# A change to a kernel

A Trainium2 kernel in raw Bass. Each change is traced through the code before it is run; then its result is given, and at the end why.

## The inputs

From the reference program:

~~~python
D_MODEL = 2048
BATCH = 1
SEQ = 512
DEPTH = 1
A_HEADS = 8
A_HEAD_DIM = 64
A_WIDTH = A_HEADS * 2 * A_HEAD_DIM
B_HEADS = 8
B_HEAD_DIM = 128
B_WIDTH = B_HEADS * B_HEAD_DIM
B_GROUPS = ((128, 1), (512, 4), (2048, 16))
C_WIDTH = 1024
C_CONV = 3
N_BRANCH = 3
Q_BLOCK = 128
N_ALIBI = A_HEADS + len(B_GROUPS) * B_HEADS
RMS_EPS = 1e-6
SPLIT_SIZES = ([A_WIDTH] * 4
               + [B_WIDTH] * (3 * len(B_GROUPS))
               + [B_WIDTH]
               + [C_WIDTH] * 4
               + [N_BRANCH * D_MODEL])
N_IN = int(sum(SPLIT_SIZES))
SPLIT_POINTS = [int(v) for v in np.cumsum(SPLIT_SIZES)[:-1]]
kernel_name = "hybrid_diffattn_dilated_shortconv_gated_merge"
_drawn_inputs = setup_inputs
def setup_inputs(seed: int = 0) -> dict:
    key = jax.random.key(seed)
    ks = jax.random.split(key, 16)
    f32 = jnp.float32
    nrm = lambda k, shape, s: (jax.random.normal(k, shape, f32) * s).astype(f32)
    return {
        "x": nrm(ks[0], (BATCH, SEQ, D_MODEL), 1.0),
        "norm_g": 1.0 + nrm(ks[1], (DEPTH, D_MODEL), 0.02),
        "w_in": nrm(ks[2], (DEPTH, D_MODEL, N_IN), D_MODEL ** -0.5),
        "gate_b": nrm(ks[3], (DEPTH, N_BRANCH * D_MODEL), 0.02),
        "lambda_q1": nrm(ks[4], (DEPTH, A_HEAD_DIM), 0.1),
        "lambda_k1": nrm(ks[5], (DEPTH, A_HEAD_DIM), 0.1),
        "lambda_q2": nrm(ks[6], (DEPTH, A_HEAD_DIM), 0.1),
        "lambda_k2": nrm(ks[7], (DEPTH, A_HEAD_DIM), 0.1),
        "subln_g": 1.0 + nrm(ks[8], (DEPTH, 2 * A_HEAD_DIM), 0.02),
        "conv_w": nrm(ks[9], (DEPTH, C_CONV, C_WIDTH), C_CONV ** -0.5),
        "w_branch_a": nrm(ks[10], (DEPTH, A_WIDTH, D_MODEL), A_WIDTH ** -0.5),
        "w_branch_b": nrm(ks[11], (DEPTH, B_WIDTH, D_MODEL), B_WIDTH ** -0.5),
        "w_branch_c": nrm(ks[12], (DEPTH, C_WIDTH, D_MODEL), C_WIDTH ** -0.5),
        "w_out": nrm(ks[13], (DEPTH, D_MODEL, D_MODEL), D_MODEL ** -0.5),
        "final_g": 1.0 + nrm(ks[14], (D_MODEL,), 0.02),
    }
def setup_inputs(seed=0):
    import zlib
    import numpy as np
    out = dict(_drawn_inputs(seed))
    spreads = {}
    factors = {'norm_g': 3.526,
     'gate_b': 8.0,
     'lambda_q1': 2.884,
     'lambda_k1': 7.938,
     'lambda_q2': 8.0,
     'lambda_k2': 3.275,
     'subln_g': 8.0,
     'final_g': 2.784}
    for name, (base, spread) in spreads.items():
        noise = np.random.default_rng([zlib.crc32(name.encode()), seed]).standard_normal(out[name].shape)
        drawn = base * np.exp(spread * noise) if base else spread * noise
        out[name] = __import__('jax').numpy.asarray(drawn.astype(out[name].dtype))
    for name, factor in factors.items():
        out[name] = (out[name] * factor).astype(out[name].dtype)
    return out
~~~

## The kernel

This version passes the check below. Parts that the changes do not touch are left out, as marked.

~~~python
import math
from contextlib import ExitStack
from dataclasses import dataclass
import concourse.bass as bass
from concourse import mybir
P = 128
D = 2048
T = 512
KT = D // P
# ... lines 10 to 16 stand in the diff
EPS = 1e-6
FAR = 1e30
HIGH = 3e38
SCALE_A = 64 ** -0.5
SCALE_B = 128 ** -0.5
C_MA, C_M0, C_M12, C_MASK = 0, 512, 512 + 515, 1283
C_ID, C_ONE, C_END = 0, 128, 256
# ... lines 24 to 35 stand in the diff
R_B = R_G + (QUADS_G - QUADS_V) * STEPS
R_O = R_B + QUADS_B * STEPS_B
X_V = UNITS_V
X_H = X_V + 8 * (QUADS_V - 1)
# ... lines 40 to 46 left out
W11, W12, W21, W22 = range(4)
P1, P5, P6, P2, P7, P3, P4 = range(PRODUCTS)
ORDER_B = [P1, P2, P6, P5, P7, P3, P4]
ON_X, ON_Z, ON_Y = range(3)
CHAIN = [ON_X, ON_Z, ON_X, ON_Y, ON_X, ON_Z, ON_X]
# ... lines 52 to 56 left out
SLOT = {0: 0, 3: 0, 1: 1, 2: 1}
# ... lines 58 to 65 stand in the diff
ADD_3, ADD_2, ADD_4 = (0, 1, 3, 4), (5, 7, 8, 9), (12, 13, 15, 16)
@dataclass
class Head:
# ... lines 69 to 73 left out
    def slot(self, t):
        return (R_H + NHU1 * self.k + t) % RING
    def bank(self, b):
# ... lines 77 to 85 stand in the diff
def fixed(n):
# ... lines 87 to 89 left out
def first_unit(q):
    if q == 0:
        return 0
    return UNITS_V + STEPS * (q - 1) if q < QUADS_V else R_G + STEPS * (q - QUADS_V)
# ... lines 94 to 118 left out
TURN_SPLIT = [0, 1, 2, 3, 4, 6, 8, 10]
TURN_COPY = [5, 7, 9, 11]
def turns_freed(i, idx):
    back = (idx - 2) % TURNS
    kind = TURN_COPY if back in TURN_COPY else TURN_SPLIT
# ... lines 124 to 129 left out
def program(nc, wst, wg, ws, x_t, x_tok, cols_d, rows_d, lam_d, const_d, mask_d, out_d):
    f32, f32r = mybir.dt.float32, mybir.dt.float32r
    ALU, ACT, AX = mybir.AluOpType, mybir.ActivationFunctionType, mybir.AxisListType
    c_dram = nc.dram_tensor("c_dram", (QUADS_C, T // P, P, D // 2), f32, kind="Internal").ap()
# ... lines 134 to 139 stand in the diff
            return lambda name, shape, dt=f32: c.enter_context(nc.sbuf_tensor(name, shape, dt))
        def sem(name):
            return ctx.enter_context(nc.semaphore(name))
# ... lines 143 to 147 left out
        rcol, nrcol = sb("rcol", [P, T // P]), sb("nrcol", [P, T // P])
# ... lines 149 to 153 left out
        w_hi = [sb(f"w_hi{i}", [P, HU], f32r) for i in range(RING)]
        w_lo = [sb(f"w_lo{i}", [P, HU], f32r) for i in range(RING)]
# ... lines 156 to 218 left out
        pb = [ctx.enter_context(nc.psum_tensor(f"proj{i}", [P, T], f32)) for i in range(RING)]
        sc_ps = [ctx.enter_context(nc.psum_tensor(f"sc_ps{i}", [P, T], f32)) for i in range(2)]
        tr_ps = [ctx.enter_context(nc.psum_tensor(f"tr_ps{i}", [P, T], f32)) for i in range(2)]
        o_ps = ctx.enter_context(nc.psum_tensor("o_ps", [P, T], f32))
# ... lines 223 to 229 left out
        t1, t2, t4 = [[part(tb, n) for n in at] for at in ((0, 1), (3, 2), (4, 5))]
        t3 = b12
        f1, f2, f4 = [part(tb_f, n) for n in (1, 2, 5)]
# ... lines 233 to 240 left out
        operands_y = [{p: quarter_of(*home) for p, home in homes.items()} for homes in (homes_1, homes_2, homes_1)]
# ... lines 242 to 254 left out
        operands_o = [o11, o_t1, o_t2, o21, o_t3, o22, o_t4]
# ... lines 256 to 259 left out
        parts = [rows[:, C * n:C * (n + 1)] for n in range(4)]
        pairs = [sc_ps, tr_ps, [o_ps, pb[0]], [pb[1], pb[2]]]
# ... lines 262 to 268 stand in the diff
        x_in = [sem(f"x_in{i}") for i in range(len(X_LOADS))]
        res_in = [sem(f"res_in{i}") for i in range(4)]
        raw_in = [sem(f"raw_in{i}") for i in range(RING)]
        k1_in = [sem(f"k1_in{i}") for i in range(NU)]
# ... lines 273 to 275 left out
        osum_in, osum_done, osum_stored = sem("osum_in"), sem("osum_done"), sem("osum_stored")
        y_stored = [sem(f"y_stored{b}") for b in range(3)]
        g_stored = [sem(f"g_stored{b}") for b in range(8)]
        out_stored = sem("out_stored")
        hi_done, lo_done, pe_used = sem("hi_done"), sem("lo_done"), sem("pe_used")
        evac_done = sem("evac_done")
# ... lines 282 to 290 left out
        t_ready, t_free, tg_free = sem("t_ready"), sem("t_free"), sem("tg_free")
        o_ready, o_free = sem("o_ready"), sem("o_free")
        bias_begun, biased, exp_done, p_ready = sem("bias_begun"), sem("biased"), sem("exp_done"), sem("p_ready")
# ... lines 294 to 296 left out
        b_saved, b_back = sem("b_saved"), sem("b_back")
# ... lines 298 to 303 stand in the diff
        sum_done, got, gate_done = sem("sum_done"), sem("got"), sem("gate_done")
# ... lines 305 to 312 left out
        dve_step = sem("dve_step")
# ... lines 314 to 483 left out
        def _(pe):
            pe.sem_inc(pe_used, RING)
            def three(out, w_h, w_l, a_h, a_l, first, last, shared=False):
                nc.tensor.matmul(out, w_h, a_h, start=first, stop=False, skip_group_check=shared)
                nc.tensor.matmul(out, w_h, a_l, start=False, stop=False, skip_group_check=shared)
                return nc.tensor.matmul(out, w_l, a_h, start=False, stop=last, skip_group_check=shared)
# ... lines 490 to 495 left out
            def scaled(i, b):
                pe.wait_ge(evac_done, NBLK1 * i + (RING + ENTRY[b] + 1))
# ... lines 498 to 504 left out
            def scores_a(i, q):
                n = P * (q + 1)
                scaled(i, AK)
                pe.wait_ge(biased, 8 * i + (q + 1))
                for step, (q_part, k_part) in enumerate(((qk_hi, qk_hi), (qk_hi, qk_lo), (qk_lo, qk_hi))):
                    for m in range(2):
                        rows, qs = slice(64 * m, 64 * m + 64), slice(P * q, P * q + P)
                        end = nc.tensor.matmul(sc_ps[m][:, 0:n], q_part[AQ][rows, qs], k_part[AK][rows, 0:n],
                                               start=step == 0, stop=step == 2)
                end.then_inc(s_ready, 1)
# ... lines 515 to 520 left out
            def probs_a(i, q):
                pe.wait_ge(p_ready, 8 * i + (q + 1))
                turn(i, q, [pr[:, n * P:(n + 1) * P] for n in range(q + 1)])
            def values_a(i):
                pe.wait_ge(t_free, len(TURN_SPLIT) * i + (1 + 4))
                pe.wait_ge(vl_done, 2 * i + 1)
                pe.wait_ge(o_free, 2 * i + 1)
                for n in range(4):
                    end = three(o_ps[:, n * P:T], v_hi[:, n, :], v_lo[:, n, :], pt_a[0][:, n, n * P:T],
                                pt_a[1][:, n, n * P:T], n == 0, n == 3)
                end.then_inc(o_ready, 1)
# ... lines 532 to 546 left out
            def probs_b(i, c):
                pe.wait_ge(p_ready, 8 * i + (5 + c))
                turn(i, TURN_P[c], [pr[:, n * P:(n + 1) * P] for n in range(4)])
                turn(i, TURN_P[c] + 1, [pr[:, n * P:(n + 1) * P] for n in range(4, 6)])
# ... lines 551 to 585 left out
            def plain_quad():
                for n in range(UNITS_V):
# ... lines 588 to 590 left out
                        pe.wait_ge(lam_read, 1)
# ... lines 592 to 603 stand in the diff
                        token_sums()
            def blocks(h):
                i, fresh, last = h.i, h.j is None and h.k == 0, h.j is None and h.k == HEADS - 1
                for w in range(Q0, NBLK1):
# ... lines 608 to 613 left out
                    if w == Q0:
                        if fresh:
                            pe.wait_ge(got, evicted(QUADS_V - 1, 6, 1))
                        turn_block(h, AQ)
                    if w == K0:
# ... lines 619 to 628 stand in the diff
                        scores_b(i - 1, w)
                    if w < 5 and not fresh:
                        probs_b(i - 1, w - 1)
                    if w == Q0 and not fresh:
                        pe.wait_ge(evac_done, NBLK1 * i + (ENTRY[AK] + 1))
# ... lines 634 to 652 stand in the diff
                    if h:
# ... lines 654 to 662 left out
            def product(r, operand, banks, p, free=None, after=None, nu=NU):
                hi, lo = operand
                for u in range(nu):
# ... lines 666 to 674 left out
                    end.then_inc(pe_used, 1)
                    if after:
# ... lines 677 to 683 stand in the diff
                if q == QUADS_V + 1 and p == P1:
# ... lines 685 to 692 left out
            def between_g(q, p):
                def after(u):
                    n = NU * p + u
                    if q == 1 and n == 9:
# ... lines 697 to 705 stand in the diff
                            values_b(HEADS - 1)
                    h, at = divmod(STEPS * (q - QUADS_V) + n - TAIL, TAIL_STEP)
# ... lines 708 to 758 left out
            for qb in range(QUADS_B):
# ... lines 760 to 766 stand in the diff
                    if (p, u) in ((P1, 0), (P1, 1), (P5, 1)):
                        turn_merged(5, {(P1, 0): 3, (P1, 1): 1, (P5, 1): 2}[p, u])
# ... lines 769 to 779 left out
            def last_product(r, operand, banks, free):
                hi, lo = operand
                for s, u in LAST_ORDER:
# ... lines 783 to 793 left out
                    elif u == NU - 1:
                        end.then_inc(first_block, 1)
            for q in range(QUADS_O):
                for p in range(PRODUCTS):
# ... lines 798 to 806 stand in the diff
# ... lines 807 to 843 left out
            def load_sums(m):
                act.wait_ge(osum_stored, 16 * m + 16)
                act.dma_start(ssum[:, :, :], ws[bass.ds(m, 1), :, :, :].rearrange("o t p q -> p (o t) q")).then_inc(osum_in, 16)
            def store_sums(m):
                act.wait_ge(osum_done, m + 1)
                act.dma_start(s_dram[bass.ds(m, 1), :, :, :].rearrange("o t p q -> p (o t) q"), ssum[:, :, :]).then_inc(osum_stored, 16)
# ... lines 850 to 886 left out
            def high_turn(h, b):
                act.wait_ge(a_turned, 2 * h.i + (TURNED.index(b) + 1))
                nc.scalar.activation(qk_hi[b][:, :], pb[h.bank(b)][:, :], ACT.Copy).then_inc(a_hi, 1)
# ... lines 890 to 897 stand in the diff
            def turned_a(i, q):
                turned(i, q, pt_a[0][:, 0:q + 1, q * P:(q + 1) * P], q + 1)
            def turned_b(i, c):
                turned(i, TURN_P[c], pt_b[0][:, :, c, :], 4)
                act.wait_ge(t_ready, TURNS * i + (TURN_P[c] + 2))
                nc.scalar.activation(pt_g[:, :, c, :], tr_ps[1][:, 0:2 * P].rearrange("p (n q) -> p n q", n=2),
                                     ACT.Copy).then_inc(tg_free, 1)
            def exps_a(i, q):
                exps(i, q, sc, [(m * T, m * T + P * (q + 1)) for m in range(2)])
            def exps_b(i, c):
                exps(i, 4 + c, sc, [(0, 6 * P)])
            def load_v(i, n, tile, ready, classes):
                src = c_dram[n, :, :, :].rearrange("s p q -> (s p) q")[:, bass.ds(P * i, P)]
                src = src.rearrange("(b c) q -> b c q", c=4) if classes else src.rearrange("(s p) q -> p s q", s=4)
                act.dma_start(tile[:, :, :], src).then_inc(ready, 16)
            def load_mask(i, lo, hi, ready):
                act.dma_start(masks[:, lo:hi], mask_d[bass.ds(i, 1), :, lo:hi].rearrange("o p q -> p (o q)")).then_inc(ready, 16)
            def high_v(tile):
                nc.scalar.activation(v_hi[:, :, :], tile[:, :, :], ACT.Copy).then_inc(vh_done, 1)
            def squares_o(i):
                act.wait_ge(silu_done, 2 * i + 1)
                act.wait_ge(o_ready, 2 * i + 1)
                nc.scalar.activation(sq_a[:, :], o_ps[:, :], ACT.Square)
                nc.scalar.activation(sq_hi[:, :], o_ps[:, :], ACT.Square).then_inc(sq_ready, 1)
# ... lines 922 to 925 left out
            def head(h):
                i, fresh, last = h.i, h.j is None and h.k == 0, h.j is None and h.k == HEADS - 1
                def split(t):
                    if last and t >= NHU1 - RING:
                        hi_g(QUADS_V, t - (NHU1 - RING))
                    else:
                        split_1(h, t)
                    m = h.sums(t, LOAD_AT)
                    if m is not None:
                        load_sums(m)
                    m = h.sums(t, SAVE_AT)
                    if m is not None:
                        store_sums(m)
                for w in range(Q0, NBLK1):
# ... lines 940 to 947 left out
                    if last and w == 6:
# ... lines 949 to 957 stand in the diff
                    if w == 4:
# ... lines 959 to 965 stand in the diff
                        load_v(i, Q_V, v_b, vb_in, False)
# ... lines 967 to 972 stand in the diff
                            store_y(i - 1, 1, y_b)
                        for g in (1, 2):
# ... lines 975 to 983 stand in the diff
                        high_v(v_a)
                    if w == 3 and not fresh:
                        act.wait_ge(vb_in, 16 * i)
                        act.wait_ge(o_ready, 2 * i - 1)
# ... lines 988 to 992 left out
                    if w == 3:
                        for b in SPLIT:
# ... lines 995 to 1014 stand in the diff
                for s in range(2):
                    act.wait_ge(got, evicted(q, LAST_OF[d], s))
                    if q < QUADS_C:
# ... lines 1018 to 1024 stand in the diff
                        act.wait_ge(got, evicted(q, LAST_OF[d], s))
                    else:
                        to = g_dram[b, 2 * (d % 2) + s, :, C * cg:C * (cg + 1)]
                        act.wait_ge(gate_done, 8 * (q - QUADS_C) + 2 * GATE_ORDER.index(d) + s + 1)
# ... lines 1029 to 1035 stand in the diff
                if n - 1 in TANH_AT:
# ... lines 1037 to 1062 left out
            for q in range(1, QUADS_V):
                for n in range(STEPS):
# ... lines 1065 to 1067 left out
                    if q == 1 and n == 5:
                        act.wait_ge(got, 8)
                        store_plain(1)
                    if q == 1 and n == 6:
                        comb_high(3, t3[0], f3, (comb_sum, 3))
# ... lines 1073 to 1078 stand in the diff
                        load_qa(0)
# ... lines 1080 to 1126 left out
            for q in range(QUADS_V, QUADS_G):
                for n in range(RING if q == QUADS_V else 0, STEPS):
                    hi_g(q, n)
                    h, at = divmod(STEPS * (q - QUADS_V) + n - TAIL, TAIL_STEP)
                    if 0 <= h < HEADS:
# ... lines 1132 to 1144 stand in the diff
                            act.wait_ge(o_free, 2 * HEADS + 1)
# ... lines 1146 to 1158 left out
            def first_of(qb, p):
# ... lines 1160 to 1165 left out
                elif qb:
                    act.wait_ge(m_got, gated(qb - 1, {P1: 3, P6: 2}[p], 1))
                elif p == P1:
# ... lines 1169 to 1175 stand in the diff
                pair = qb % 2
# ... lines 1177 to 1265 left out
        def _(dve):
            steps = {"base": 0, "n": 0, "i": 0, "per": 0}
            def link(ins):
                steps["n"] += 1
                ins.then_inc(dve_step, 1)
                done = steps["base"] + steps["n"]
                dve.wait_ge(dve_step, steps["per"] * steps["i"] + done if steps["per"] else done)
# ... lines 1273 to 1310 left out
                ins.then_inc(sum_done, 1)
# ... lines 1312 to 1323 stand in the diff
                tt(w_lo[slot][:, :], raw[x][:, :], w_hi[slot][:, :].bitcast(f32), ALU.subtract).then_inc(lo_done, 1)
# ... lines 1325 to 1390 left out
            def combine_h(w):
                if w == 3:
                    dve.wait_ge(osum_stored, 16 * SUMMED + 16)
                if 3 <= w < 6:
# ... lines 1395 to 1403 stand in the diff
                i, bank = h.i, pb[h.bank(w)]
                if h.j is None and h.k == 0 and w == Q0:
                    dve.wait_ge(rstd_set, 1)
                dve.wait_ge(pe_used, NHU1 * i + (R_H + 2 * (w - Q0) + 2 + RING))
                if w in classed:
                    ins = tt(as_class(blk[w][:, :]), by_class(bank[:, :]), by_class(rstd[:, :]), ALU.mult)
# ... lines 1410 to 1421 stand in the diff
                    end = ttr(sc_a[:, m, 0:n], masks[:, C_MA + T - n:C_MA + T], sc_ps[m][:, 0:n], -SCALE_A, HIGH,
                              ALU.add, ALU.min, nmax[:, m:m + 1])
                end.then_inc(biased, 1)
            def norm_a(i, q):
                n = P * (q + 1)
                dve.wait_ge(exp_done, 8 * i + (q + 1))
                link(nc.vector.reciprocal(rsum[:, :], sums[:, :]))
                link(tt(rsum[:, 1:2], rsum[:, 1:2], lam_col[:, :], ALU.mult))
                link(ts(tmp_a[:, 0:n], sc_a[:, 1, 0:n], rsum[:, 1:2], None, ALU.mult))
                stt(pr[:, 0:n], sc_a[:, 0, 0:n], rsum[:, 0:1], tmp_a[:, 0:n], ALU.mult, ALU.subtract).then_inc(p_ready, 1)
            def low_turn(h, b):
                dve.wait_ge(a_hi, 2 * h.i + (TURNED.index(b) + 1))
# ... lines 1434 to 1442 stand in the diff
                link(ttr(sc[:, 0:T], masks[:, m0:m0 + T], sc_ps[0][:, :], -SCALE_B, HIGH, ALU.add, ALU.min, low[:, 0:1]))
# ... lines 1444 to 1446 left out
            def norm_b(i, c):
                dve.wait_ge(exp_done, 8 * i + (5 + c))
                link(nc.vector.reciprocal(rsum[:, 0:1], sums[:, 0:1]))
                ts(pr[:, :], sc[:, 0:6 * P], rsum[:, 0:1], None, ALU.mult).then_inc(p_ready, 1)
# ... lines 1451 to 1466 left out
            def turned_a(i, q):
                turned(i, q, *[t[:, 0:q + 1, q * P:(q + 1) * P] for t in pt_a], q + 1)
            def turned_b(i, c):
                turned(i, TURN_P[c], *[t[:, :, c, :] for t in pt_b], 4)
                dve.wait_ge(t_ready, TURNS * i + (TURN_P[c] + 2))
# ... lines 1472 to 1474 left out
            def inverse_a(i):
                dve.wait_ge(sd_ready, i + 1)
                link(nc.vector.reciprocal(inv_a[:, :], inv_a[:, :]))
            def norm_o(i):
                stt(o_a[:, :], o_ps[:, :], gsub[:, :], inv_a[:, :], ALU.mult, ALU.mult).then_inc(o_free, 1)
# ... lines 1480 to 1483 left out
            def low_squares(i):
                dve.wait_ge(sq_ready, i + 1)
                tt(sq_lo[:, :], sq_a[:, :], sq_hi[:, :].bitcast(f32), ALU.subtract).then_inc(sq_split, 1)
            def head(h):
                i, fresh, last = h.i, h.j is None and h.k == 0, h.j is None and h.k == HEADS - 1
                def split(t):
                    if last and t >= NHU1 - RING:
                        lo_g(QUADS_V, t - (NHU1 - RING))
                    else:
                        split_1(h, t)
                    m = h.sums(t, SUM_AT)
                    if m is not None:
                        sum_units(m)
                for w in range(Q0, NBLK1):
# ... lines 1498 to 1511 stand in the diff
                        low_turn(h, AK)
                    if last:
                        combine_h(w)
                    if w == 4 and not fresh:
                        low_v(2 * i, v_b)
                        inverse_a(i - 1)
                        norm_o(i - 1)
                    if w == 5 and not fresh:
                        join_a(i - 1)
# ... lines 1521 to 1557 stand in the diff
                if p == 0 and q >= QUADS_C:
                    dve.wait_ge(brow_in, 16 * (q - QUADS_C + 1))
# ... lines 1560 to 1596 left out
            def tail(h, at):
# ... lines 1598 to 1615 left out
                if at == 17:
                    dve.wait_ge(c_vt, h + 1)
# ... lines 1618 to 1624 stand in the diff
                        add_units(kind, q, at.index(n))
# ... lines 1626 to 1655 left out
            for q in range(1, QUADS_V):
                for n in range(STEPS):
# ... lines 1658 to 1664 left out
                    if q == 1:
# ... lines 1666 to 1671 left out
                        if n == 12:
# ... lines 1673 to 1678 stand in the diff
                        take_g(q, EVICT_AT[n])
# ... lines 1680 to 1691 left out
            for q in range(QUADS_V, QUADS_G):
                for n in range(RING if q == QUADS_V else 0, STEPS):
# ... lines 1694 to 1697 left out
                    if q > QUADS_V:
                        if n == 2:
                            take_g(q - 1, 6)
# ... lines 1701 to 1715 stand in the diff
                            turned_b(HEADS - 1, 3)
# ... lines 1717 to 1734 left out
                    if q == QUADS_G - 1:
                        if n in (16, 17, 20, 24):
                            sum_y(0, (P5, P6, P7, P4)[(16, 17, 20, 24).index(n)])
                        if n in (18, 19, 25, 27):
                            low_y(0, (18, 19, 25, 27).index(n))
# ... lines 1740 to 1746 stand in the diff
# ... lines 1747 to 1816 left out
            def take_o(q, p, blocks=(0, 1)):
# ... lines 1818 to 1824 left out
                for s in blocks:
                    if not first:
# ... lines 1827 to 1833 stand in the diff
                for s in blocks:
                    dve.wait_ge(sq_done, 8 * q + 2 * SQ_ORDER.index(d) + s + 1)
# ... lines 1836 to 1919 left out
def kernel(**inputs):
# ... lines 1921 to 1945 left out
    w_in = get("w_in")[0]
# ... lines 1947 to 1956 stand in the diff
# ... lines 1957 to 1966 left out
    ws = np.concatenate([quarters(w).transpose(0, 2, 1, 3, 4).reshape(-1, 4, P, HU)
                         for w in [get(f"w_branch_{x}")[0] for x in "abc"] + [get("w_out")[0], w_quads[:, QUADS_V * D // 2:(QUADS_V + 1) * D // 2]]])
# ... lines 1969 to 1984 left out
~~~

## The check

Each version is built for the chip and then run in the instruction-level simulator with its race detector on. The run must end, and the outputs must be finite and agree with the reference within bounds. A version can fail by a data race, a semaphore race, a deadlock, NaN or inf, wrong values, a read of memory that it has not written, or a refusal by the build. The simulator fills memory that was never written with NaN and refuses most reads of bytes that still belong to an earlier tile.

## Change 1, to the kernel above

~~~diff
--- before.py
+++ after.py
@@ -10,7 +10,7 @@
 HEADS = 8
 HU = 8 * P
 RING = 3
-NBLK1, NHU1 = 10, 16
+NBLK1, NHU1 = 9, 14
 W1 = HEADS * NHU1
 H, C = T // 2, 512
 LAM_INIT = 0.8 - 0.6 * math.exp(-0.3 * 0)
@@ -24,12 +24,13 @@
 S_G, S_SUB, S_CONV = 0, 16, 17
 S_END = 41
 TO_LINE, TO_LINE_1 = 24, 8
-AQ, AK, Q0, K0, Q1, K1, Q2, K2, AZ, BZ = range(NBLK1)
+AQ, AK, Q0, K0, Q1, K1, Q2, K2, BZ = range(NBLK1)
+AZ = NBLK1
 ENTRY = {AQ: 0, Q0: 1, AK: 2, K0: 3} | {b: b for b in range(Q1, NBLK1)}
 PRODUCTS, STEPS = 7, 28
 UNITS_V = 16
-QUADS_V, QUADS_C, QUADS_G, QUADS_O = 6, 10, 16, 2
-Q_AQ, Q_V = 1, 3
+QUADS_V, QUADS_C, QUADS_G, QUADS_O = 7, 11, 17, 2
+Q_AQ, Q_A, Q_V = 1, 3, 4
 QUADS_B, STEPS_B, NU = 6, 14, 4
 R_H = UNITS_V + (QUADS_V - 1) * STEPS
 R_G = R_H + W1
@@ -58,8 +59,9 @@
 GATED = [0, 3, 1, 2]
 Y_AT = {0: [7, 9, 10, 11], 2: [9, 10, 11, 13]}
 LOAD_AT, SUM_AT, SAVE_AT = 0, 2, 3
-SUMS_FIRST = (0, 4, 8, 12)
-SUMS_LOOP = (2, 6, 12, 16, 20, 24, 28, 34, 40, 44)
+SUMS_QUAD, SUM_QUAD_AT = 9, (13, 14, 15, 16)
+SUMS_FIRST = (0, 4, 8)
+SUMS_LOOP = (0, 4, 8, 12, 16, 20, 24, 28, 32, 36)
 TAIL, TAIL_STEP = STEPS * (QUADS_C - QUADS_V) + 8, 20
 LAST_ORDER = [(0, 0), (1, 0), (0, 1), (0, 2), (0, 3), (1, 1), (1, 2), (1, 3)]
 R1, R3, R2, R4 = range(4)
@@ -77,9 +79,9 @@
         return (NBLK1 * self.k + ENTRY[b]) % RING
     def sums(self, t, at):
         if self.j is None:
-            return SUMS_FIRST.index(t - at) if self.k == 0 and t - at in SUMS_FIRST else None
+            return 1 + SUMS_FIRST.index(t - at) if self.k == 0 and t - at in SUMS_FIRST else None
         n = NHU1 * (self.k - 1) + t - at
-        return len(SUMS_LOOP) * self.j + (len(SUMS_FIRST) + SUMS_LOOP.index(n)) if n in SUMS_LOOP else None
+        return len(SUMS_LOOP) * self.j + (1 + len(SUMS_FIRST) + SUMS_LOOP.index(n)) if n in SUMS_LOOP else None
     def loads(self, t):
         n = (X_H + NHU1 * self.k + t) // RING + 1
         return n if self.j is None else NHU1 * self.j + n
@@ -134,6 +136,7 @@
     b_dram = nc.dram_tensor("b_dram", (2, P, 8, H), f32, kind="Internal").ap()
     y_dram = nc.dram_tensor("y_dram", (3 * HEADS, P, T), f32, kind="Internal").ap()
     g_dram = nc.dram_tensor("g_dram", (3, 4, P, D), f32, kind="Internal").ap()
+    z_dram = nc.dram_tensor("z_dram", (HEADS, P, T), f32, kind="Internal").ap()
     s_dram = nc.dram_tensor("s_dram", (SUMMED, 4, P, HU), f32, kind="Internal").ap()
     with ExitStack() as ctx:
         def sb_in(c):
@@ -262,7 +265,7 @@
         def banks_g(q, p):
             if q == QUADS_V:
                 return {ON_X: [pb[2], pb[1]], ON_Z: sc_ps, ON_Y: pairs[2]}[CHAIN[p]]
-            return pairs[(q + CHAIN[p]) % 3]
+            return pairs[(q - QUADS_V + CHAIN[p]) % 3]
         plain = [[sc_ps[0], sc_ps[1], tr_ps[0], tr_ps[1]], [pb[1], pb[2], o_ps, pb[0]]]
         cols_in, lam_ones_in, ident_in = sem("cols_in"), sem("lam_ones_in"), sem("ident_in")
         mask_a_in, mask_b_in = sem("mask_a_in"), sem("mask_b_in")
@@ -298,6 +301,7 @@
         qa_in = {b: sem(f"qa_in{b}") for b in TURNED}
         a_turned, a_hi = sem("a_turned"), sem("a_hi")
         sq_summed = sem("sq_summed")
+        za_in, z_scaled = sem("za_in"), sem("z_scaled")
         va_in, vb_in, vg_in, vh_done, vl_done = sem("va_in"), sem("vb_in"), sem("vg_in"), sem("vh_done"), sem("vl_done")
         c_in, c_th, c_silu, c_v, c_u = sem("c_in"), sem("c_th"), sem("c_silu"), sem("c_v"), sem("c_u")
         c_vt, c_ut, c_y = sem("c_vt"), sem("c_ut"), sem("c_y")
@@ -592,12 +596,12 @@
                     pe.wait_ge(lo_done, n + 1)
                     slot = n % RING
                     for kk in range(2):
-                        k, cs = 2 * u + kk, slice(C * kk, C * (kk + 1))
+                        k = 2 * u + kk
                         if half == 0:
                             pe.wait_ge(xl_done, k + 1)
                         for b in range(4):
-                            ts = slice(P * b, P * (b + 1))
-                            end = three(plain[half][b][:, :], act_hi[:, k, ts], act_lo[:, k, ts], w_hi[slot][:, cs], w_lo[slot][:, cs],
+                            ws = slice(C * kk + P * b, C * kk + P * (b + 1))
+                            end = three(plain[half][b][:, :], w_hi[slot][:, ws], w_lo[slot][:, ws], act_hi[:, k, :], act_lo[:, k, :],
                                         k == 0, k == KT - 1)
                     end.then_inc(pe_used, 1)
                     if n == 6:
@@ -619,10 +623,12 @@
                         if not fresh:
                             pe.wait_ge(sd_ready, i)
                         turn_block(h, AK)
-                    if last and w == 9:
-                        values_a(i)
-                        probs_b(i, 0)
-                        scores_b(i, 1)
+                    if 4 <= w < 8:
+                        scores_a(i, w - 4)
+                    if w == BZ:
+                        scores_b(i, 0)
+                    if 5 <= w < 9:
+                        probs_a(i, w - 5)
                     pe.wait_ge(lo_done, NHU1 * i + (R_H + t + 2))
                     multiply(h.bank(w), h.slot(t + 1), act_hi, act_lo, 8, False, True)
                     if w < 4 and not fresh:
@@ -634,19 +640,10 @@
                         squares_a(i - 1, pb[h.bank(AK)])
                     if w == 5 and not fresh:
                         values_b(i - 1)
-                    if 4 <= w < 8:
-                        scores_a(i, w - 4)
-                    if 5 <= w < 9:
-                        probs_a(i, w - 5)
-                    if w == 8:
-                        scores_b(i, 0)
-                    if w == 9:
-                        if last:
-                            scores_b(i, 2)
-                        else:
-                            values_a(i)
-                            scores_b(i, 1)
-                            probs_b(i, 0)
+                    if w == BZ:
+                        values_a(i)
+                        scores_b(i, 1)
+                        probs_b(i, 0)
             def turn_tail(h, at):
                 if at == 6:
                     pe.wait_ge(c_v, h + 1)
@@ -677,7 +674,7 @@
                         after(u)
             def free_g(q, p):
                 if q == 1 and p in (P1, P5, P2):
-                    return got, [{P1: 4, P5: 6, P2: 2}[p]] * 2
+                    return got, [{P1: 2, P5: 4, P2: 6}[p]] * 2
                 if q == QUADS_V and p in (P1, P5, P2):
                     return {P1: (evac_done, [NBLK1 * HEADS + RING] * 2), P5: (biased, [8 * HEADS + 1] * 2),
                             P2: (o_free, [2 * HEADS + 1] * 2)}[p]
@@ -697,9 +694,10 @@
                         root_row()
                     if q == QUADS_V:
                         if n == 1:
-                            scaled(HEADS - 1, AZ)
+                            scaled(HEADS - 1, Q2)
                             squares_a(HEADS - 1, pb[0])
-                            scores_b(HEADS - 1, 3)
+                        if n in (1, 3):
+                            scores_b(HEADS - 1, (n + 3) // 2)
                         if n in (1, 3, 5):
                             probs_b(HEADS - 1, (n + 1) // 2)
                         if n == 7:
@@ -760,7 +758,7 @@
                 for i, p in enumerate(ORDER_B):
                     if qb % 2 == 0:
                         pe.wait_ge(ylo_done, 7 * (qb // 2) + i + 1)
-                    product(R_B + STEPS_B * qb + 2 * i, operands_y[qb // 2][p], pairs[(QUADS_G + qb + CHAIN[p]) % 3], p,
+                    product(R_B + STEPS_B * qb + 2 * i, operands_y[qb // 2][p], pairs[(QUADS_G - QUADS_V + qb + CHAIN[p]) % 3], p,
                             free_b(qb, p), turns_b(qb, 2 * i), 2)
             def turns_o(p):
                 def after(u):
@@ -798,9 +796,9 @@
                     if q == 0:
                         pe.wait_ge(comb_lo, 9 + p)
                     if q == QUADS_O - 1 and p == P4:
-                        last_product(R_O + STEPS * q + NU * p, operands_o[p], pairs[(QUADS_G + QUADS_B + q + CHAIN[p]) % 3], free_o(q, p))
+                        last_product(R_O + STEPS * q + NU * p, operands_o[p], pairs[(QUADS_G - QUADS_V + QUADS_B + q + CHAIN[p]) % 3], free_o(q, p))
                         continue
-                    product(R_O + STEPS * q + NU * p, operands_o[p], pairs[(QUADS_G + QUADS_B + q + CHAIN[p]) % 3], p, free_o(q, p),
+                    product(R_O + STEPS * q + NU * p, operands_o[p], pairs[(QUADS_G - QUADS_V + QUADS_B + q + CHAIN[p]) % 3], p, free_o(q, p),
                             turns_o(p) if q == 0 and p in (P1, P5) else None)
         @block.scalar
         def _(act):
@@ -890,8 +888,13 @@
             def load_qa(i):
                 for n, b in enumerate(TURNED):
                     load_v(i, Q_AQ + n, qa[b], qa_in[b], False)
+            def load_z(i):
+                act.dma_start(z_a[:, :], z_dram[bass.ds(i, 1), :, :].rearrange("o p q -> p (o q)")).then_inc(za_in, 16)
             def tanh_half(i, w):
-                act.wait_ge(evac_done, NBLK1 * i + (RING + ENTRY[w] + 1))
+                if w == AZ:
+                    act.wait_ge(z_scaled, i + 1)
+                else:
+                    act.wait_ge(evac_done, NBLK1 * i + (RING + ENTRY[w] + 1))
                 nc.scalar.activation(th[:, :], blk[w][:, :], ACT.Tanh, scale=0.5).then_inc(th_ready, 1)
             def store_y(i, b, tile):
                 act.dma_start(y_dram[bass.ds(i + HEADS * b, 1), :, :].rearrange("o p q -> p (o q)"), tile[:, :]).then_inc(y_stored[b], 16)
@@ -949,9 +952,12 @@
                         comb_high(5, t1[0], f1, (comb_sum, 5))
                     if last and w == 8:
                         comb_high(6, t2[0], f2, (comb_sum, 6))
-                    if last and w == 9:
-                        squares_o(i)
-                        turned_b(i, 0)
+                    if 5 <= w < 9:
+                        turned_a(i, w - 5)
+                    if 4 <= w < 8:
+                        exps_a(i, w - 4)
+                    if w == BZ:
+                        exps_b(i, 0)
                     split(t + 1)
                     if fresh and w == 3:
                         store_gate(QUADS_V - 1, 2)
@@ -959,7 +965,7 @@
                         if fresh:
                             for n in range(8):
                                 act.wait_ge(g_stored[n], 16 * QUADS_V)
-                        load_v(i, 0, v_a, va_in, False)
+                        load_v(i, Q_A, v_a, va_in, False)
                         if not last:
                             load_qa(i + 1)
                     if w == 6:
@@ -967,6 +973,7 @@
                         if not fresh:
                             act.wait_ge(y_ready, i)
                             store_y(i - 1, 0, y_a)
+                        load_z(i)
                     if w == 7:
                         if not fresh:
                             act.wait_ge(o_free, 2 * i + 1)
@@ -975,9 +982,7 @@
                             load_v(i, Q_V + g, v_g[g], vg_in, True)
                     if w < 5 and not fresh:
                         turned_b(i - 1, w - 1)
-                    if 5 <= w < 9:
-                        turned_a(i, w - 5)
-                    if w == 9 and not last:
+                    if w == BZ:
                         turned_b(i, 0)
                     if w == 7:
                         act.wait_ge(va_in, 16 * i + 16)
@@ -995,20 +1000,12 @@
                             split_block(i, b)
                     if w == 3 and not fresh:
                         tanh_half(i - 1, BZ)
-                    if 4 <= w < 8:
-                        exps_a(i, w - 4)
                     if w == 7 and not last:
                         load_mask(i + 1, C_MA, C_M0, mask_a_in)
-                    if w == AZ:
+                    if w == 7:
                         tanh_half(i, AZ)
-                    if w >= 8:
-                        exps_b(i, w - 8)
-                    if last and w == 9:
-                        act.wait_ge(vb_in, 16 * i + 16)
-                        act.wait_ge(o_ready, 2 * i + 1)
-                        high_v(v_b)
-                        exps_b(i, 2)
-                    elif w == 9:
+                    if w == BZ:
+                        exps_b(i, 1)
                         squares_o(i)
             GATE_ORDER = [0, 3, 1, 2]
             def tanh_gate(q, d):
@@ -1018,7 +1015,7 @@
                         continue
                     nc.scalar.activation(gin[:, 2 * d + s, :], gin[:, 2 * d + s, :], ACT.Tanh, scale=0.5).then_inc(gate_done, 1)
             def store_gate(q, d):
-                b, cg = (q - QUADS_C) // 2, 2 * (q % 2) + d // 2
+                b, cg = (q - QUADS_C) // 2, 2 * ((q - QUADS_C) % 2) + d // 2
                 for s in range(2):
                     if q < QUADS_C:
                         to = c_dram[q, 2 * (d % 2) + s, :, C * (d // 2):C * (d // 2 + 1)]
@@ -1029,7 +1026,7 @@
                     act.dma_start(to, gin[:, 2 * d + s, :]).then_inc(g_stored[2 * d + s], 16)
             def store_plain(half):
                 for b in range(4):
-                    act.dma_start(c_dram[0, b, :, C * half:C * (half + 1)], gin[:, 4 * half + b, :]).then_inc(g_stored[4 * half + b], 16)
+                    act.dma_start(z_dram[4 * half + b, :, :], gin[:, 4 * half + b, :]).then_inc(g_stored[4 * half + b], 16)
             def end_of(q, n):
                 if n in TANH_AT:
                     tanh_gate(q, TANH_AT[n])
@@ -1073,6 +1070,11 @@
                     if q == 1 and n == 21:
                         comb_high(4, t4[0], f4, (comb_sum, 4))
                     end_of(q, n)
+                    if q == QUADS_V - 1 and n == SUMS_QUAD:
+                        act.wait_ge(pe_used, RING + first_unit(q) + 2 * NU)
+                        load_sums(0)
+                    if q == QUADS_V - 1 and n == SUM_QUAD_AT[-1] + 1:
+                        store_sums(0)
                     if q == QUADS_V - 1 and n == 16:
                         for m in range(8):
                             act.wait_ge(g_stored[m], 16 * Q_V)
@@ -1132,13 +1134,17 @@
                         tail(h, at)
                     if q == QUADS_V:
                         if n == 3:
+                            turned_b(HEADS - 1, 1)
+                            exps_b(HEADS - 1, 2)
                             root_o(HEADS - 1, pb[0])
-                            turned_b(HEADS - 1, 1)
                         if n == 4:
+                            act.wait_ge(vb_in, 16 * HEADS)
+                            act.wait_ge(o_ready, 2 * HEADS - 1)
+                            high_v(v_b)
+                        if n == 5:
+                            turned_b(HEADS - 1, 2)
                             exps_b(HEADS - 1, 3)
                             tanh_half(HEADS - 1, BZ)
-                        if n == 5:
-                            turned_b(HEADS - 1, 2)
                         if n == 7:
                             turned_b(HEADS - 1, 3)
                         if n == 11:
@@ -1169,7 +1175,7 @@
                     act.wait_ge(got, evicted(QUADS_G - 1, P4, 1))
                 elif p == P6:
                     act.wait_ge(y_stored[2], 16 * (HEADS + 1))
-                bank = pairs[(QUADS_G + qb + CHAIN[p]) % 3]
+                bank = pairs[(QUADS_G - QUADS_V + qb + CHAIN[p]) % 3]
                 for s in range(2):
                     nc.scalar.activation(parts[2 * SLOT[d] + s], bank[s][:, :], ACT.Copy, scale=float(sign)).then_inc(d_first, 1)
             def copy_merged(qb, d):
@@ -1312,12 +1318,19 @@
             def comb_low(dst, whole, hi, n):
                 dve.wait_ge(comb_hi, n)
                 tt(dst, whole, hi.bitcast(f32), ALU.subtract).then_inc(comb_lo, 1)
+            def sum_unit(m, step):
+                if step == 0:
+                    dve.wait_ge(osum_in, 16 * (m + 1))
+                    link(tt(ssum[:, W22, :], ssum[:, W22, :], ssum[:, W21, :], ALU.add))
+                if step == 1:
+                    tt(ssum[:, W21, :], ssum[:, W21, :], ssum[:, W11, :], ALU.add)
+                if step == 2:
+                    link(tt(ssum[:, W11, :], ssum[:, W11, :], ssum[:, W22, :], ALU.add))
+                if step == 3:
+                    tt(ssum[:, W12, :], ssum[:, W12, :], ssum[:, W11, :], ALU.add).then_inc(osum_done, 1)
             def sum_units(m):
-                dve.wait_ge(osum_in, 16 * (m + 1))
-                link(tt(ssum[:, W22, :], ssum[:, W22, :], ssum[:, W21, :], ALU.add))
-                tt(ssum[:, W21, :], ssum[:, W21, :], ssum[:, W11, :], ALU.add)
-                link(tt(ssum[:, W11, :], ssum[:, W11, :], ssum[:, W22, :], ALU.add))
-                tt(ssum[:, W12, :], ssum[:, W12, :], ssum[:, W11, :], ALU.add).then_inc(osum_done, 1)
+                for step in range(4):
+                    sum_unit(m, step)
             def split_1(h, t):
                 slot, x = h.slot(t + RING), h.raw_slot(t + RING)
                 dve.wait_ge(hi_done, NHU1 * h.i + (R_H + t + RING + 1))
@@ -1395,9 +1408,9 @@
                     comb_1(w - 3)
                 if w in (6, 7):
                     comb_2(w - 6, 4)
+                if w == 7:
+                    comb_low(t1[1], f1, t1[0], 5)
                 if w == 8:
-                    comb_low(t1[1], f1, t1[0], 5)
-                if w == 9:
                     comb_low(t2[1], f2, t2[0], 6)
             classed = {Q0, Q1, K1, Q2, K2}
             def scale_block(h, w):
@@ -1410,12 +1423,15 @@
                 else:
                     ins = tt(blk[w][:, :], bank[:, :], rstd[:, :], ALU.mult)
                 ins.then_inc(evac_done, 1)
-            def bias_a(i, q):
+            def scale_z(i):
+                dve.wait_ge(za_in, 16 * i + 16)
+                tt(z_a[:, :], z_a[:, :], rstd[:, :], ALU.mult).then_inc(z_scaled, 1)
+            def bias_a(i, q, fresh):
                 n = P * (q + 1)
                 dve.wait_ge(s_ready, 8 * i + (q + 1))
-                if q:
+                if q or not fresh:
                     dve.wait_ge(p_ready, 8 * i + q)
-                else:
+                if q == 0:
                     dve.wait_ge(mask_a_in, 16 * i + 16)
                 dve.sem_inc(bias_begun, 1)
                 for m in range(2):
@@ -1434,9 +1450,8 @@
                 tt(qk_lo[b][:, :], pb[h.bank(b)][:, :], qk_hi[b][:, :].bitcast(f32), ALU.subtract).then_inc(evac_done, 1)
             def bias_b(i, c):
                 dve.wait_ge(s_ready, 8 * i + (5 + c))
-                if c:
-                    dve.wait_ge(p_ready, 8 * i + (4 + c))
-                else:
+                dve.wait_ge(p_ready, 8 * i + (4 + c))
+                if c == 0:
                     dve.wait_ge(mask_b_in, 16 * i + 16)
                 dve.sem_inc(bias_begun, 1)
                 m0 = C_M0 + 3 - c
@@ -1498,14 +1513,16 @@
                     t = 2 * (w - Q0)
                     if w < 5 and not fresh:
                         norm_b(i - 1, w - 1)
-                    if fresh and w == 5:
+                    split(t)
+                    if fresh and w == 4:
                         for n in range(8):
                             dve.wait_ge(g_stored[n], 16 * QUADS_V)
+                    if 4 <= w < 8:
+                        bias_a(i, w - 4, fresh)
+                    if w == BZ:
+                        bias_b(i, 0)
                     if 5 <= w < 9:
-                        norm_a(i, w - 5)
-                    if w == 9:
-                        norm_b(i, 0)
-                    split(t)
+                        turned_a(i, w - 5)
                     if w == Q0:
                         low_turn(h, AQ)
                     if w == K0:
@@ -1521,37 +1538,29 @@
                         silu(i - 1, 1, BZ)
                     if w == 6 and not fresh:
                         join_b(i - 1)
-                    if w == 8:
+                    if w == BZ:
                         low_v(2 * i + 1, v_a)
-                    if w == 9:
                         silu(i, 0, AZ)
-                    if last and w == 9:
-                        turned_b(i, 0)
-                        bias_b(i, 1)
+                        norm_b(i, 0)
+                    if 4 <= w < 8:
+                        norm_a(i, w - 4)
                     scale_block(h, w)
+                    if w == 7:
+                        scale_z(i)
                     split(t + 1)
                     if w < 4 and not fresh:
                         bias_b(i - 1, w)
-                    if 4 <= w < 8:
-                        bias_a(i, w - 4)
-                    if w == 8:
-                        bias_b(i, 0)
                     if w < 5 and not fresh:
                         turned_b(i - 1, w - 1)
-                    if 5 <= w < 9:
-                        turned_a(i, w - 5)
                     if w == 3:
                         for b in SPLIT:
                             split_block(i, b)
-                    if w == 9:
+                    if w == BZ:
+                        bias_b(i, 1)
+                        turned_b(i, 0)
+                        low_squares(i)
                         if last:
-                            low_squares(i)
                             norm_b(i, 1)
-                            bias_b(i, 2)
-                        else:
-                            bias_b(i, 1)
-                            turned_b(i, 0)
-                            low_squares(i)
             def take_g(q, p):
                 d, sign, first = GIVES[p]
                 dve.wait_ge(pe_used, RING + first_unit(q) + NU * (p + 1))
@@ -1618,7 +1627,7 @@
                     stt(c_b, c_b, 0.5, v_ps[:, :], ALU.mult, ALU.mult).then_inc(c_y, 1)
             def take_plain(half, b):
                 dve.wait_ge(pe_used, RING + UNITS_V // 2 * (half + 1))
-                ts(gin[:, 4 * half + b, :], plain[half][b][:, :], rcol[:, b:b + 1], None, ALU.mult).then_inc(got, 1)
+                nc.vector.tensor_copy(gin[:, 4 * half + b, :], plain[half][b][:, :]).then_inc(got, 1)
             def sums_of(q, n):
                 for kind, at in ((R3, ADD_3), (R2, ADD_2), (R4, ADD_4)):
                     if n in at:
@@ -1673,6 +1682,8 @@
                             row_of_roots()
                         if n == 23:
                             comb_low(t4[1], f4, t4[0], 4)
+                    if q == QUADS_V - 1 and n in SUM_QUAD_AT:
+                        sum_unit(0, SUM_QUAD_AT.index(n))
                     if 24 <= n and q < QUADS_V - 1:
                         add_units(R1, q + 1, n - 24)
                     if n in EVICT_AT:
@@ -1701,15 +1712,16 @@
                         sums_of(q, n)
                     else:
                         if n == 3:
+                            bias_b(HEADS - 1, 2)
                             turned_b(HEADS - 1, 1)
                             norm_b(HEADS - 1, 2)
-                            bias_b(HEADS - 1, 3)
                         if n == 6:
                             inverse_a(HEADS - 1)
                             norm_o(HEADS - 1)
                         if n == 4:
                             low_v(2 * HEADS, v_b)
                         if n == 5:
+                            bias_b(HEADS - 1, 3)
                             turned_b(HEADS - 1, 2)
                             norm_b(HEADS - 1, 3)
                         if n == 7:
@@ -1740,7 +1752,7 @@
             def add_product(qb, p):
                 d, first, op = {P2: (0, P1, ALU.add), P7: (3, P5, ALU.subtract), P3: (1, P6, ALU.add)}[p]
                 dve.wait_ge(pe_used, RING + R_B + STEPS_B * qb + 2 * ORDER_B.index(p) + 2)
-                bank = pairs[(QUADS_G + qb + CHAIN[p]) % 3]
+                bank = pairs[(QUADS_G - QUADS_V + qb + CHAIN[p]) % 3]
                 for s in range(2):
                     dve.wait_ge(d_first, first_in(qb, first, s))
                     tt(parts[2 * SLOT[d] + s], parts[2 * SLOT[d] + s], bank[s][:, :], op).then_inc(d_added, 1)
@@ -1827,7 +1839,7 @@
                         dve.wait_ge(o_got, o_taken(q, GIVES.index((d, sign, True)), s))
                     cg = 2 * q + d // 2
                     tile = res[:, 2 * (d % 2) + s, C * cg:C * (cg + 1)]
-                    bank = pairs[(QUADS_G + QUADS_B + q + CHAIN[p]) % 3][s]
+                    bank = pairs[(QUADS_G - QUADS_V + QUADS_B + q + CHAIN[p]) % 3][s]
                     stt(tile, bank[:, :], 0.5 * sign, tile, ALU.mult, ALU.add).then_inc(o_got, 1)
             SQ_ORDER = [0, 3, 1, 2]
             def times_g(q, d, blocks=(0, 1)):
@@ -1947,10 +1959,10 @@
     wi = [units(w_in, half) for half in range(2)]
     nb = HEADS
     b0 = 4 * nb
-    order = [b0, b0 + nb, b0 + 3 * nb, b0 + 4 * nb, b0 + 6 * nb, b0 + 7 * nb, 3 * nb, b0 + 9 * nb]
+    order = [b0, b0 + nb, b0 + 3 * nb, b0 + 4 * nb, b0 + 6 * nb, b0 + 7 * nb, b0 + 9 * nb]
     c0 = b0 + 10 * nb
     g0 = (c0 + 4 * nb) * P
-    w_quads = np.concatenate([w_in[:, n * P:(n + nb) * P] for n in (2 * nb, 0, nb, b0 + 2 * nb, b0 + 5 * nb, b0 + 8 * nb)]
+    w_quads = np.concatenate([w_in[:, n * P:(n + nb) * P] for n in (3 * nb, 0, nb, 2 * nb, b0 + 2 * nb, b0 + 5 * nb, b0 + 8 * nb)]
                              + [w_in[:, (c0 + n * nb) * P:(c0 + (n + 1) * nb) * P] for n in (1, 2, 3, 0)]
                              + [w_in[:, g0:]], axis=1)
     wst = np.empty((W1, P, HU), np.float32)
~~~

### Trace

1. The hunks in order.
- Constants: `NBLK1, NHU1 = 9, 14`; AZ leaves the projected blocks; QUADS_V/C/G become 7/11/17; `Q_A`, `SUMS_QUAD` and `SUM_QUAD_AT` are new, the sums lists change, and the formulas in `Head.sums` add one.
- `z_dram`, `za_in` and `z_scaled` are added; the bank rotation subtracts QUADS_V.
- PE: plain quad operands swapped; `scores_a`, `probs_a` and `scores_b(i, 0)` placed before the second `multiply`; block BZ takes `values_a`, `scores_b(i, 1)`, `probs_b(i, 0)`; `free_g` and the first steps of quad QUADS_V change.
- ACT: `load_z`, `tanh_half` on `z_scaled`, `turned_a` and `exps_a` before `split(t + 1)`, `store_plain` to `z_dram`, sum unit 0 in quad `QUADS_V - 1`, a new tail order.
- DVE: `sum_unit`, `scale_z`, new waits in `bias_a` and `bias_b`, `bias_a` and `turned_a` moved within the block, `norm_a` moved one block earlier, a plain `tensor_copy`, a new tail order.
- Host: the block order loses `3 * nb`, and `w_quads` starts with it.

2. Ring and bank arithmetic. R_H was 16+5·28 = 156 and is now 16+6·28 = 184. Slots follow `(R_H + NHU1*k + t) % RING`. One loop trip of three heads moves 42 units, and 42 % 3 = 0. Banks use `(9*k + ENTRY) % 3`, so 27 blocks per trip, also 0 mod 3. Static indices repeat across trips.

3. Sums. Unit 0 runs in quad 6. The fresh head takes 1, 2, 3. Each trip takes ten, the last starting at n = 36 and saving at 39, below 42. Two trips give 1+3+20 = 24, the same as 4+20 before. The count closes.

4. Pair rotation. For q = 1, (1-7)%3 = 0: X = `sc_ps`, Z = `tr_ps`, Y = `[o_ps, pb[0]]`. P1 is X, P5 is Z, and P2 is `CHAIN[3]` = Y. The old table gave sc 2, tr 4, o/pb0 6; the new one gives P1 2, P5 4, P2 6, so each pair keeps its count. For q = 6 the offset is 2, as old q = 5 had; QUADS_B starts at 10%3 = 1, as 16%3 did.

5. Plain quad. Stationary is now a 128-column weight slice at `C*kk + P*b`, moving is `act_hi[:, k, :]`, 512 columns, one bank. The output is z transposed, head `4*half + b`. Row scaling moves to `scale_z` with `rstd`. `store_plain` writes `z_dram[4 * half + b]`; host `3 * nb` is the old AZ block. The fresh head waits all eight `g_stored` at w = 4, before `load_z` at w = 6. The layout agrees.

6. `z_a` chain. `load_z(i)` at w = 6 follows `y_ready >= i` for a later head, so the previous gate product has ended. `scale_z` waits `za_in >= 16i+16`; `tanh_half(i, AZ)` waits `z_scaled >= i+1`; DVE's `silu(i, 0, AZ)` comes a block later. Whether `blk[AZ]`, index 9, is still `z_a` lies in left-out lines.

7. Can the moved scores deadlock at w = 4, i = 1? PE `scores_a(1, 0)` waits `biased >= 9`. With the count begun one ahead for the free bank, this is met by `bias_b(0, 3)`, issued at w = 3. DVE `bias_a(1, 0)` waits `s_ready >= 9` and `p_ready >= 8`; the latter is `norm_b(0, 3)`, earlier at w = 4. ACT `exps_a(1, 0)` follows. PE needs `lo_done` for unit t+1, split RING units ahead. No cycle here.

8. Who protects `pr`, the single tile written by `norm_a` and `norm_b` and read by PE turns? DVE's only evidence that PE has read it is the `t_ready` wait in `turned_b` and, through ACT, the one in ACT's `turned_a`.
- w = 5: `turned_a(i, 0)` now precedes `norm_a(i, 1)`. Ordered. w = 6 and 7 run likewise.
- w = 8: `turned_a(i, 3)` precedes `norm_b(i, 0)`. Ordered.
- w = 2 of the next head: `norm_b(i-1, 1)` follows `turned_b(i-1, 0)`. Ordered.
- w = 3: `norm_b(i-1, 2)` follows `turned_b(i-1, 1)`. Ordered.
- w = 4: `norm_b(i-1, 3)` follows `turned_b(i-1, 2)`; then the same block runs `if 4 <= w < 8: norm_a(i, w - 4)`, which is `norm_a(i, 0)`. `turned_b(i-1, 3)` stands after `split(t + 1)`, later in the queue.

9. Does anything else order `norm_a(1, 0)` after PE's `probs_b(0, 3)`? PE at w = 4 issues `scores_a(1, 0)`, then `multiply(... h.slot(t + 1) ...)`, then `probs_b(i - 1, w - 1)`, which reads `pr[:, 0:768]`. `norm_a` waits only `exp_done >= 9` and its own links. That count comes from ACT's `exps_a(1, 0)`, which stands before ACT's `turned_b(0, 3)`, and which depends on `bias_a(1, 0)` and so on `scores_a(1, 0)`. Every link ends ahead of `probs_b(0, 3)` in PE's order. `scale_block(h, 4)` has a `pe_used` wait, yet it follows `norm_a`. The body of `exps` is left out; a wait there that shows the previous turn done, such as a `t_ready` wait, would be needed to close this, and nothing printed points to one.

10. Result of step 9: `norm_a(1, 0)` writes `pr[:, 0:128]` while `probs_b(0, 3)` still has to read or is reading it. PE's wait `p_ready >= 8` is already met by `norm_b(0, 3)`. The Trainium skill's overview page calls engines independent processors, with unsynchronised access to one memory a hazard. Formerly `norm_a(i, 0)` ran at w = 5, after `turned_b(i-1, 3)` at w = 4; the move drops that cover.

11. Remaining: the fresh head has no previous turn, so i = 0 is clean at w = 4. `sc_a` against `norm_b(i-1, 3)` is covered by `if q or not fresh: dve.wait_ge(p_ready, 8 * i + q)`. In the tail, `turned_b(HEADS-1, 1)` precedes `norm_b(HEADS-1, 2)`, and `turned_b(.., 2)` precedes `norm_b(.., 3)`. `norm_b(i, 1)` for the last head follows `turned_b(i, 0)`.

12. Weighing. The unordered pair on `pr` arises in every head from i = 1 on. The write would probably land during the 24 matmuls of `multiply`, giving wrong values too, but the race detector should meet the unordered accesses first. The forecast is a data race on `pr` between DVE's `norm_a(1, 0)` and PE's turns of `probs_b(0, 3)`.

Verdict before the run: it fails with a data race (chance of passing: 7 in 100).

### Result

The version failed with a data race.

~~~text
RaceCondition: Single-core race (core 0)
WRITE(pr) without proper synchronization with prior op READ(pr) which is PE instruction #3020, but this WRITE is only synchronized with PE instructions through #2995.
Prior Instruction I-4461 :  PE Matmult wait:S[t_free]>=R[PE_tmp_4369] out=[dt.float32@tr_ps0_set:[[512, 128], [1, 128]]] in=[dt.float32@ident_set:[[128, 128], [1, 128]], dt.float32@pr_set:[[768, 128], [1, 128]]] start_tensor_calc=True stop_tensor_calc=True is_transpose=True tile_size=(128, 128) tile_position=(0, 0) 
Current Instruction I-17839 : DVE TensorScalarPtr wait:S[dve_step]>=R[DVE_tmp_17836] out=[dt.float32@pr_set:[[768, 128], [1, 128]]] in=[dt.float32@sc_set:[[1024, 128], [1, 128]], dt.float32@rsum_set:[[2, 128], [1, 1]], dt.float32@tmp_a_set:[[512, 128], [1, 128]]] op0=AluOpType.mult reverse0=False op1=AluOpType.subtract reverse1=False apply_transpose=False is_tensor_scalar_addr=False is_scalar_tensor_tensor=True is_tensor_tensor_scan=False negate_second_output=False  update:S[p_ready]++1
~~~

## Trying a fix

Steps 8 to 10 found this fault: I-17839 is the final write of `norm_a(i, 0)` to `pr`; PE #3020, I-4461, is a turn of `probs_b(i - 1, 3)`, beyond the #2995 covered. The repair must put `norm_a(i, 0)` behind `turned_b(i - 1, 3)`; other printed `pr` writes already follow their turns.

~~~diff
--- before.py
+++ after.py
@@ -1543,5 +1543,5 @@
                         silu(i, 0, AZ)
                         norm_b(i, 0)
-                    if 4 <= w < 8:
+                    if 5 <= w < 8:
                         norm_a(i, w - 4)
                     scale_block(h, w)
@@ -1553,4 +1553,6 @@
                     if w < 5 and not fresh:
                         turned_b(i - 1, w - 1)
+                    if w == 4:
+                        norm_a(i, 0)
                     if w == 3:
                         for b in SPLIT:
~~~

At w = 4 the `t_ready` wait of `turned_b(i - 1, 3)` now precedes the write to `pr`. PE reaches those turns without `norm_a(i, 0)`, and first needs its count in `probs_a(i, 0)` at w = 5, so no cycle appears. Semaphore totals stay the same. The remaining risk is a second fault in later heads, the `z_a` path or the new tail, where left-out lines matter; passing is more likely than not. Chance of passing: 77 in 100.

The patched version failed with a data race.

~~~text
RaceCondition: Single-core race (core 0)
READ(pt_hi) without proper synchronization with prior op WRITE(pt_hi) which is Activation instruction #375, but this READ is only synchronized with Activation instructions through #373.
Prior Instruction I-13746 : ACT Activation wait:S[t_ready]>=R[Activation_tmp_13743] out=[dt.float32r@pt_hi_set:[[2048, 128], [1, 128]]] in=[dt.float32@tr_ps0_set:[[512, 128], [1, 128]], 0, 1, 0] func=ActivationFunctionType.Copy  update:S[t_hi]++1
Current Instruction I-4563 :  PE Matmult out=[dt.float32@o_ps_set:[[512, 128], [128, 4], [1, 64]]] in=[dt.float32r@pt_hi_set:[[2048, 128], [128, 4], [1, 64]], dt.float32r@v_hi_set:[[512, 128], [1, 128]]] start_tensor_calc=False stop_tensor_calc=False tile_size=(128, 128) tile_position=(0, 0) 
~~~

### A second try, on top of the first

The `pr` fault is gone from the report, and a fault that it hid shows. PE's I-4563 reads `pt_hi` into `o_ps` at four strides of 128 by 64, likely a matmul of `values_b(i - 1)`. ACT's I-13746, #375, writes one 128-column block, the shape of `turned_a(i, 0)`; so `pt_a` and `pt_b` likely share `pt_hi`. At w = 5 the change put `probs_a(i, 0)` before the second `multiply`, while `values_b(i - 1)` stayed behind it. ACT's `t_ready` wait then admits the new head's turn before PE has read the old head's. PE must issue `values_b(i - 1)` first. Moving it up, just before `probs_a`, keeps the change's schedule. At BZ and in the tail the order already holds.

~~~diff
--- before.py
+++ after.py
@@ -628,4 +628,6 @@
                     if w == BZ:
                         scores_b(i, 0)
+                    if w == 5 and not fresh:
+                        values_b(i - 1)
                     if 5 <= w < 9:
                         probs_a(i, w - 5)
@@ -639,6 +641,4 @@
                         pe.wait_ge(evac_done, NBLK1 * i + (ENTRY[AK] + 1))
                         squares_a(i - 1, pb[h.bank(AK)])
-                    if w == 5 and not fresh:
-                        values_b(i - 1)
                     if w == BZ:
                         values_a(i)
~~~

The turn whose `t_ready` count releases `turned_a(i, 0)` now follows `values_b(i - 1)` in PE's queue, so both halves of the split are written after the read. The printed suppliers `low_v(2 * i, v_b)`, `norm_o(i - 1)` and `turned_b(i - 1, 3)` all stand at w = 4. The body of `values_b` is left out: a wait on later w = 5 work would deadlock, though none is likely. Further hidden faults in the tail remain possible. Chance of passing: 77 in 100.

The patched version passed the check.

The run bears out both orders, `values_b(i - 1)` ahead of `probs_a(i, 0)` on PE and `norm_a(i, 0)` behind `turned_b(i - 1, 3)` on DVE; the patched version was not run on a chip. It cures the faults. DVE gives up `norm_a(i, 0)` ahead of `scale_block`, also in the fresh head, which has no earlier turn. The second patch was run only on top of the first. Both tries say "must" too strictly, since any wait that shows the old reads done would order the write; for `pr`, the `s_ready` wait of `bias_a(i, 0)` would do so if `probs_b(i - 1, 3)` stood ahead of `scores_a(i, 0)` on PE again (not tried). That `pt_a` and `pt_b` share `pt_hi`, and what `values_b` waits for, were guesses at left-out lines.

## Why change 1 failed

The rule comes from the code. DVE may rewrite `pr` only after a wait has shown that PE finished turning the old contents. Before the change `norm_a(i, 0)` ran at w = 5, behind two such waits at w = 4: the `t_ready` wait of `turned_b(i - 1, 3)`, and the `s_ready` wait of `bias_a(i, 0)`, since PE issued `scores_a(i, 0)` behind `probs_b(i - 1, 3)`. The change moved `norm_a(i, 0)` ahead of the first and `scores_a(i, 0)` ahead of the turns, so neither covers them.

The second fault has a like rule: the results of a new head's turns may overwrite the split probabilities only after a wait has shown that the matmuls have read the old ones. Here the `t_ready` wait shows it only if the turns stand behind those matmuls in PE's queue. Before the change `values_b(i - 1)` stood ahead of `probs_a(i, 0)` at w = 5, so the count that released the overwrite also covered the read.

A chip could give wrong values too: the Trainium skill's overview has engines running independently, ordered only by semaphores, so new probabilities can overwrite unread ones (not run).

The trace in hindsight. The forecast was right, by the true cause of the first fault; steps 9 and 10 decided it and hold. Step 8 is wrong to call the `t_ready` wait DVE's only evidence: a wait on the count of any later PE matmul shows the read done as well, as `s_ready` did before the change. The result settles step 9: no wait hidden in `exps` covers the read. The gap of 25 instructions also fits step 12's 24 matmuls, which rest on left-out lines. Step 12's guess that the write would land during them is not borne out by that run: the message names the read as the prior operation.

The trace missed the second fault. Step 8 follows `pr` through its turns, but no step follows the turned results in `pt_a` and `pt_b`, or asks where `values_b(i - 1)` stands once `probs_a(i, 0)` has moved ahead of `multiply`.

The pass of the patched version supports step 7, that the moved scores do not deadlock, and step 6, where `blk[AZ]` as `z_a` rested on left-out lines.

To carry over. When a write to a reused tile moves earlier in its engine's queue, or the instruction whose count releases it moves ahead of the last read in the reader's queue, check that some wait before the write still shows that read done; a chain through another engine counts only if it starts from that read or from a later instruction in the reader's queue. Then do the same for each tile written further down the moved chain.
